# A change to a kernel

A Trainium2 kernel in raw Bass. Each change is traced through the code before it is run; then its result is given, and at the end why.

## The inputs

From the reference program:

~~~python
D_MODEL = 2048
BATCH = 1
SEQ = 256
DEPTH = 2
W_CONV = D_MODEL // 2
HEAD_DIM = 64
N_Q_HEADS = (D_MODEL // 2) // HEAD_DIM
N_KV_HEADS = N_Q_HEADS // 4
GQA_GROUP = N_Q_HEADS // N_KV_HEADS
W_ATT = N_Q_HEADS * HEAD_DIM
W_KV = N_KV_HEADS * HEAD_DIM
W_MIX = W_CONV + W_ATT
IN_SPLITS = [W_CONV, W_CONV, W_CONV, W_ATT, W_KV, W_KV, W_ATT]
W_IN = sum(IN_SPLITS)
CONV_WIDTH = 31
CONV_PAD = CONV_WIDTH // 2
WINDOW = 128
BLK = 128
NUM_BUCKETS = 32
MAX_DISTANCE = 128
PLE_DIM = 256
EPS = 1e-6
NEG = -1e30
DEPTH_2 = 1
D_MIX = D_MODEL
RWKV_HEAD = 64
RWKV_WIDTH = D_MIX // 2
RWKV_HEADS = RWKV_WIDTH // RWKV_HEAD
DECAY_LORA = 64
AAA_LORA = 64
GATE_LORA = 160
GN_EPS = 64e-5
QK_NOPE = 128
QK_ROPE = 64
V_HEAD = 128
MLA_WIDTH = D_MIX - RWKV_WIDTH
MLA_HEADS = MLA_WIDTH // V_HEAD
Q_LORA = 512
KV_LORA = 512
ROPE_THETA = 10000.0
Q_BLOCK = 128
D_FF = 5632
CONV_W = 3
NORM_EPS = 1e-6
NEG_INF = -1e30
D_IN = sum(IN_SPLITS_2)
_drawn_inputs = setup_inputs
def setup_inputs(seed=0):
    out = dict(first_inputs(seed))
    for name, value in second_inputs(seed + 1).items():
        if name != "x":
            out[name + "_2"] = value
    return out
def setup_inputs(seed=0):
    import zlib
    import numpy as np
    out = dict(_drawn_inputs(seed))
    spreads = {}
    factors = {'norm_g': 4.811,
     'conv_b': 3.686,
     'cln_g': 6.134,
     'cln_b': 7.198,
     'sink': 8.0,
     'pe_g': 3.612,
     'rwkv_w2_2': 32.399,
     'rwkv_k_k_2': 15.575,
     'rwkv_gn_w_2': 11.149,
     'rwkv_gn_b_2': 31.183,
     'mla_q_norm_g_2': 8.0,
     'mla_kv_norm_g_2': 5.586,
     'ffn_conv_b_2': 19.193,
     'rwkv_k_a_2': 3.38,
     'ffn_norm_g_2': 5.172}
    for name, (base, spread) in spreads.items():
        noise = np.random.default_rng([zlib.crc32(name.encode()), seed]).standard_normal(out[name].shape)
        drawn = base * np.exp(spread * noise) if base else spread * noise
        out[name] = jnp.asarray(drawn.astype(out[name].dtype))
    for name, factor in factors.items():
        out[name] = (out[name] * factor).astype(out[name].dtype)
    return out
~~~

## The kernel

This version passes the check below. Parts that the changes do not touch are left out, as marked.

~~~python
import numpy as np
from contextlib import ExitStack
import concourse.bass as bass
from concourse import mybir
F32 = mybir.dt.float32
F32R = mybir.dt.float32r
I32 = mybir.dt.int32
ALU = mybir.AluOpType
ACT = mybir.ActivationFunctionType
AX = mybir.AxisListType
P = 128
D = 2048
T = 256
KB = D // P
DEPTH = 2
HEADS, KV_HEADS, DH = 16, 4, 64
# ... lines 17 to 47 left out
    at = 0
# ... lines 49 to 61 left out
        self.sem = ctx.enter_context(nc.semaphore(name))
# ... lines 63 to 69 left out
        now.sem, now.base = self.sem, self.base
# ... lines 71 to 105 left out
def program(nc, xT, pT, weights, params, sinks, rel_bias, lora, positions, consts, onehot, band_mask, masks, inv_freq, table, chunk_mats, out):
    ctx = ExitStack()
    with ctx:
        word = 0
        def place(name, shape, dtype=F32, at=None):
            nonlocal word
            n = int(np.prod(shape[1:]))
            n = (n + 7) // 8 * 8
            if at is None:
                at, word = word, word + n
            assert 4 * (at + n) <= room, (name, at + n, room // 4)
            return nc.alloc_sbuf_tensor_at(name, list(shape), dtype, offset=base + 4 * at)
# ... lines 118 to 125 left out
        ones = place("ones", [P, P])
# ... lines 127 to 143 left out
        arena = word
        arena_n = room // 4 - arena
        ps = ctx.enter_context(nc.psum_tensor("ps", [P, 8, 512], F32))
# ... lines 147 to 162 left out
        def spread(x, n, at=1):
# ... lines 164 to 167 left out
        def sp_unit(sp, u0, j, i=0):
            sp.wait_ge(mm_done.sem, 4 * i + (u0 + j + 1))
            load_unit(sp, u0 + j + RING, None if isinstance(i, int) and i == 0 else 4 * i + (u0 + j + RING))
        def act_split(act, u0, j, i=0):
# ... lines 172 to 174 left out
        def dve_split(v_, u0, j, i=0, width=UNIT):
# ... lines 176 to 179 left out
        def pool_split(pool, u0, j, i=0):
# ... lines 181 to 200 left out
        def act_cross(act, u0, j, i, b, read, bank=None):
# ... lines 202 to 205 left out
        def pe_unit(pe, u0, j, i, op, kb=KB, k0=0, start=True, stop=True, bank=None, need=1, ready=None, wide=False, order=None, free=False, within=None, filler=None):
            u = u0 + j
            pe.wait_ge(lo_done.sem, 4 * i + (u + 1))
            if not free and (need == 1 or start):
                pe.wait_ge(ev_done.sem, 4 * i + (u + 2 - need))
            b = u % 2 if bank is None else bank
            for n, k in enumerate(order or range(kb)):
                if within is not None and n == within[0]:
                    within[1]()
                if filler is not None:
                    keep_running(pe, u, *filler(k))
                if ready is not None:
                    pe.wait_ge(*ready(k0 + k + 1))
                if wide:
                    mm = both_halves(pe, u, b, k * P, op, k0 + k, start and n == 0, stop and n == kb - 1)
                else:
                    mm = products(pe, u, ps[:, b, 0:T], k * P, op, k0 + k, start and n == 0, stop and n == kb - 1)
            mm.then_inc(mm_done.sem, 1)
# ... lines 224 to 227 left out
        def units(eng, u0, n, body, chain=None, per=0, head=0):
# ... lines 229 to 270 left out
        rb = place("rb", [BUCKETS, HEADS], at=arena)
        oh = place("oh", [BUCKETS, 512], at=arena + 16)
        bm = place("bm", [HEADS, 512], at=arena + 528)
# ... lines 274 to 280 left out
        def prologue():
            block = Stage()
            @block.sync
            def _(sp):
# ... lines 285 to 298 left out
                for dst, src in ((ones[:, :], consts[1, :, :]), (ident[:, :], consts[0, :, :]), (head_ones[:, :], consts[2, :, :]),
# ... lines 300 to 305 left out
            def _(act):
# ... lines 307 to 331 left out
                for q in range(4):
                    act.activation(quarters(sqs[0], q), quarters(hT, q), ACT.Square).then_inc(sq_in.sem, 1)
# ... lines 334 to 352 left out
                        ins.then_inc(lo_done.sem, 1)
                    else:
                        ins.then_inc(half_lo.sem, 1)
                low_half(0, 0)
                for k in range(KB):
                    if k == KB // 4:
                        low_half(0, 1)
                    v.wait_ge(*hi_new(k + 1))
                    v.scalar_tensor_tensor(opnd[1][:, k, T:2 * T], hT[:, k, :], g[:, k:k + 1], opnd[1][:, k, 0:T].bitcast(F32),
                                           ALU.mult, ALU.subtract).then_inc(x_lo.sem, 1)
                low_half(1, 0)
                low_half(1, 1)
                split(2)
                link = dve_chain.start(v)
                total = quarters(sqs[0], 0)
                for q in range(1, 4):
                    v.wait_ge(*sq_in(q + 1))
                    link(v.tensor_tensor(total, total, quarters(sqs[0], q), ALU.add))
                link(v.tensor_tensor(total[:, 0:2, :], total[:, 0:2, :], total[:, 2:4, :], ALU.add))
                v.tensor_tensor(ssq[:, :], total[:, 0, :], total[:, 1, :], ALU.add).then_inc(x_sum.sem, 1)
                link.end()
                split(3)
                v.wait_ge(*table_mm(1))
                v.tensor_tensor(tb[:, :], ps[0:HEADS, 2, :], bm[:, :], ALU.add).then_inc(table_sb.sem, 1)
            @block.gpsimd
            def _(pool):
                pool.memset(small[:, 2:3], 0.0).then_inc(sq_done.sem, 1)
            sq_done.passed(1)
            return block
        def stat_here(mean=0):
            return [x.ahead(n) for x, n in ((stat_mm, 1), (stat_ms, mean), (stat_rt, 1), (rs_done, 1))]
        def stat_pe(pe, stat, bank=7):
            pe.matmul(ps[:, bank, 0:T], ones[:, :], ssq[:, :], start=True, stop=True).then_inc(stat[0].sem, 1)
        def stat_dve(v, stat):
            v.wait_ge(*stat[2](1))
            v.reciprocal(rs[:, :], sq[:, :]).then_inc(stat[3].sem, 1)
            v.wait_ge(*stat[3](1))
        def stat_act(act, stat, bank=7):
            act.wait_ge(*stat[0](1))
            act.activation(sq[:, :], ps[:, bank, 0:T], ACT.Sqrt, scale=1.0 / D, bias=small[:, 7:8]).then_inc(stat[2].sem, 1)
        SLOTS = [("val", 0), ("glu", 0), ("v", 0), ("v", 1), ("k", 0), ("k", 1), ("val", 1), ("glu", 1)]
        for g in range(6):
            SLOTS += [("q", g), ("bz", g), ("val", g + 2), ("glu", g + 2)]
        SLOTS += [("q", 6), ("bz", 6), ("q", 7), ("bz", 7)] + [("az", c) for c in range(CB)]
        GATED = [m for m, (kind, n) in enumerate(SLOTS) if kind in ("glu", "bz", "az")]
        PAIRS = HEADS // 2
        taps_in_part = (8, 8, 8, 7)
        a_in = place("a_in", [P, T + 2 * PAD], at=arena)
        q_s = place("q_s", [P, 2, T], at=arena + 576)
        k_s = place("k_s", [P, 2, T], at=arena + 1088)
# ... lines 403 to 408 stand in the diff
        bz_s = place("bz_s", [P, 3, T], at=arena + 8192)
        sm = place("sm", [P, 4, T + 1], at=arena + 8960)
        v_tok = place("v_tok", [P, 2, KV_HEADS * DH], at=arena + 9992)
        p_hl = place("p_hl", [P, PE_KB, 2 * T], F32R, at=arena + 10504)
        p_in = place("p_in", [P, PE_KB, T], at=arena + 11528)
        att_probsT = [place(f"probsT{x}", [P, 8, P], at=area + x * KB * 2 * T) for x in range(2)]
        att_keysT = [place(f"keysT{x}", [P, KV_HEADS, T], at=area + x * KB * 2 * T + 8 * P) for x in range(2)]
        fr_counts = {"p_in": 16, "p_hi": 1, "p_lo": 1, "gate": 24, "gated": 24, "y_first": 1, "sum_first": 1, "y_sum": 1,
# ... lines 417 to 423 stand in the diff
        ml, wi, ch, no = {}, {}, {}, {}
        gs = {n: sig("gate_" + n) for n in ("g_hi", "g_lo", "g_rows", "w_hi", "stack", "stack_end")}
        def reuse_front_semaphores():
            over = iter(fr_sigs.values())
            for signals, names in ((ml, ("scores", "biased", "exps", "normed", "probsT", "probsT_read", "outT", "stored", "inverse")),
                                   (wi, ("tok", "tok_read", "sc", "masked", "G", "G_read", "aq", "aq_read", "ry", "ry_read", "mn", "mn_read", "ends", "held")),
                                   (ch, ("state", "next", "y", "y_read", "mla_hi", "mla_lo", "g", "g_read", "shift")),
                                   (no, ("lora", "sq", "ln", "rstd", "gated", "hi", "lo"))):
                for n in names:
                    signals[n] = next(over).ahead(0)
        bias_ins = [sig(f"bias_in{x}") for x in range(2)]
        def phase_front(l, u0, op, nxt, ready=None, summed=None):
            conv_w = par_of("conv_w", l).rearrange("p (c k) -> p c k", k=TAPS + 1)
            g, b = par_of("cln_g", l), par_of("cln_b", l)
            sink = sink_b[:, l * HEADS:(l + 1) * HEADS]
            probsT, keysT = att_probsT[l % 2], att_keysT[l % 2]
            stat = stat_here()
            fr = {n: x.ahead(fr_counts[n]) for n, x in fr_sigs.items()}
            bias_in = [x.ahead(16 * 4) for x in bias_ins]
            th = (t1, t3)
            halves = (t2, t3)
            read = cross_read.ahead(36)
            fin_bank = (5, 3)
            e_bank = (2, 0, 1, 2, 0, 1, 2, 4)
            ahead = 1 if l == 0 else 0
            def bank_of(m):
                return (4, 3)[m - 2] if l == 0 and m in (2, 3) else (u0 + m) % 2
            stage = Stage()
            stage.fr = fr
            def operand_ready(n):
                return fr["w_lo"](n) if n <= CB else fr["lo"](n - CB)
            stage.written = operand_ready
            @stage.sync
            def _(sp):
                def bias(h):
                    if h >= 2:
                        sp.wait_ge(*fr["biased"](h - 1))
                    row = table[2 * h:2 * h + 2, 0, :]
                    hankel = bass.AP(tensor=row.tensor, offset=row.offset + 1, ap=[[1, P], [512 * P, 2], [1, BAND]])
                    sp.dma_start(bias_t[:, h % 2, :, :], hankel).then_inc(bias_in[h % 2].sem, 16)
                for m in range(46):
                    sp_unit(sp, u0, m)
                    if m == 1:
                        if l:
                            sp.wait_ge(*ready(KB))
                        sp.dma_start(p_in[:, :, :], pT[l, :, :, :].rearrange("k p t -> p k t")).then_inc(fr["p_in"].sem, 16)
                    if m == 2:
                        if l == 0:
                            sp.wait_ge(*table_sb(1))
                            sp.dma_start(table[:, 0, :], tb[:, :]).then_inc(table_out.sem, 16)
# ... lines 474 to 480 left out
                    if m % 4 == 0 and 2 <= h < PAIRS:
                        bias(h)
            @stage.scalar
            def _(act):
# ... lines 485 to 495 left out
                def exps(h):
# ... lines 497 to 503 left out
                    if h + 1 < PAIRS:
# ... lines 505 to 513 left out
                        act.wait_ge(*table_out(16))
                    act.wait_ge(*fr["mixed"](h + 1))
                    act.activation(nxt[:, CB + h, 0:T], ps[:, 7, 0:T], ACT.Copy).then_inc(fr["hi"].sem, 1)
                def affine(f):
                    y = ps[:, fin_bank[f % 2], 0:T]
                    if f == 0:
                        act.wait_ge(*fr["scaled"](1))
                    if f >= 2:
                        act.wait_ge(*fr["w_lo"](f - 1))
                    act.activation(y, y_ln[:, f, :], ACT.Identity, scale=g[:, f:f + 1], bias=b[:, f:f + 1]).then_inc(fr["affine"].sem, 1)
                    act.wait_ge(*fr["affine"](f + 1))
                    act.activation(th[f % 2][:, 0:T], y, ACT.Tanh, scale=0.5).then_inc(fr["th"].sem, 1)
                def conv_high(f):
                    if f == 0:
                        act.wait_ge(*fr["out"](PAIRS))
                    act.wait_ge(*fr["w"](f + 1))
                    act.activation(nxt[:, f, 0:T], ps[:, fin_bank[f % 2], T:2 * T], ACT.Copy).then_inc(fr["w_hi"].sem, 1)
                def even(n):
                    act.wait_ge(*fr["e_even"](n // 2 + 1))
                    return act.activation(e_raw[:, 2 * n:2 * n + 2, :], ps[:, e_bank[n], :], ACT.Copy, scale=0.5)
                for m in range(46):
                    if m == 44:
                        even(0).then_inc(fr["even_read"].sem, 1)
                    if m >= 3 * ahead:
                        act_split(act, u0, m)
                    if m == 0:
                        if l == 0:
                            act_split(act, u0, 2)
                        stat_act(act, stat)
                    if m == 3:
                        act.wait_ge(*fr["p_in"](16))
                        act.activation(p_hl[:, :, 0:T], p_in[:, :, :], ACT.Copy).then_inc(fr["p_hi"].sem, 1)
                    if m == 7:
                        act.wait_ge(ev_done.sem, u0 + SLOTS.index(("k", 1)) + 3)
                        for x in range(2):
                            for e in range(2):
                                ins = act.activation(keysT[DH * e:DH * e + DH, x:x + 3:2, :], k_s[DH * x:DH * x + DH, :, :], ACT.Copy)
                        ins.then_inc(fr["k_read"].sem, 1)
                    if m == 8:
                        act.wait_ge(*fr["tok"](1))
                        act.activation(v_tok[:, :, :], ps[:, 2, :], ACT.Copy).then_inc(fr["v_read"].sem, 1)
                        put_sink(0)
                        act.wait_ge(*fr["y_first"](1))
                        act.activation(ps[:, 7, T:2 * T], y_ln[:, 0, :], ACT.Copy).then_inc(fr["sum_first"].sem, 1)
                    h, x = (m - 9) // 4, (m - 9) % 4
                    if x == 2 and 0 <= h < PAIRS:
                        exps(h)
                    if x == 0 and h == PAIRS:
                        probs(h - 1)
                    if x == 2 and 1 <= h <= PAIRS:
# ... lines 564 to 573 stand in the diff
                    if m < 36:
                        act.wait_ge(mm_done.sem, u0 + m + 1)
                        if m >= 2:
                            act.wait_ge(ev_done.sem, u0 + m + 1)
                        act.activation(halves[m % 2][:, 0:T], ps[:, bank_of(m), T:2 * T], ACT.Copy).then_inc(read.sem, 1)
                    if x == 3 and 0 <= h < PAIRS - 1:
                        probs(h)
                    if m in GATED:
                        gate(m)
                    if m == 40:
                        act.wait_ge(*fr["var"](1))
                        act.activation(t2[:, 0:T], t2[:, 0:T], ACT.Sqrt).then_inc(fr["dev"].sem, 1)
                    if m == 44:
                        even(2).then_inc(fr["even_read"].sem, 1)
                    if 41 <= m < 45:
                        affine(2 * (m - 41))
                        affine(2 * (m - 41) + 1)
                    if m == 44:
                        even(4).then_inc(ev_done.sem, 1)
                    if m == 45:
                        even(6).then_inc(fr["even_read"].sem, 1)
                        act.wait_ge(*fr["odd_read"](3))
                        act.activation(small[:, 5:6], small[:, 5:6], ACT.Copy).then_inc(ev_done.sem, 1)
            @stage.vector
            def _(v):
                link = dve_chain.start(v)
                if l == 0:
                    v.wait_ge(*table_sb(1))
                    v.memset(small[:, 5:6], 0.0)
                link(v.memset(a_in[:, 0:PAD], 0.0))
                link(v.memset(a_in[:, PAD + T:2 * PAD + T], 0.0))
                stat_dve(v, stat)
                def evict(m):
                    kind, n = SLOTS[m]
                    src = ps[:, (u0 + m) % 2, 0:T]
                    if m < 36:
                        v.wait_ge(*read(m + 1))
                        v.wait_ge(ev_done.sem, u0 + m + 2)
                        src = ps[:, 5, T:2 * T]
                        link(v.tensor_tensor(src, ps[:, bank_of(m), 0:T], halves[m % 2][:, 0:T], ALU.add))
                    else:
                        v.wait_ge(mm_done.sem, u0 + m + 1)
                        v.wait_ge(*fr["gate"](GATED.index(m - 1) + 1))
                        src = ps[:, 6, T:2 * T]
                        link(add_halves(v, (u0 + m) % 2, src))
                    if kind == "val":
                        ins = v.scalar_tensor_tensor(t0[:, 0:T], src, 0.5, rs[:, :], ALU.mult, ALU.mult)
                    else:
                        dst = {"glu": t1[:, 0:T], "v": v_s[:, n % 2, :], "k": k_s[:, n % 2, :], "q": q_s[:, n % 2, :], "bz": bz_s[:, n % 3, :],
# ... lines 623 to 633 left out
                def conv(part, cc):
                    y = ps[:, 5, 0:T]
                    k0 = sum(taps_in_part[:part])
                    for k in range(k0, k0 + taps_in_part[part]):
# ... lines 638 to 642 left out
                        else:
                            ins = v.scalar_tensor_tensor(y_ln[:, cc, :], taps, w, y, ALU.mult, ALU.add)
# ... lines 645 to 653 left out
                            if cc < CB - 1:
                                link(v.tensor_tensor(ps[:, 7, T:2 * T], ps[:, 7, T:2 * T], y_ln[:, cc, :], ALU.add))
                            else:
                                v.tensor_tensor(y_sum[:, :], ps[:, 7, T:2 * T], y_ln[:, cc, :], ALU.add).then_inc(fr["y_sum"].sem, 1)
# ... lines 658 to 676 left out
                    link(v.reciprocal(s[:, 24:28], s[:, 12:16]))
                    v.tensor_tensor(sm[:, :, 0:T], sm[:, :, 0:T], spread(s[:, 24:28], T, 2), ALU.mult).then_inc(fr["normed"].sem, 1)
                def mixed(h):
                    v.wait_ge(*fr["out"](h + 1))
                    v.wait_ge(*fr["gated"](GATED.index(SLOTS.index(("bz", h))) + 1))
                    if h:
                        v.wait_ge(*fr["lo"](h))
                    v.scalar_tensor_tensor(ps[:, 7, 0:T], ps[:, 4, T:2 * T], 0.5, bz_s[:, h % 3, :], ALU.mult, ALU.mult).then_inc(fr["mixed"].sem, 1)
                def low_part(h):
                    v.wait_ge(*fr["hi"](h + 1))
                    v.tensor_tensor(nxt[:, CB + h, T:2 * T], ps[:, 7, 0:T], nxt[:, CB + h, 0:T].bitcast(F32), ALU.subtract).then_inc(fr["lo"].sem, 1)
                def product(f):
                    bank = fin_bank[f % 2]
                    v.wait_ge(*fr["th"](f + 1))
                    v.scalar_tensor_tensor(ps[:, bank, 0:T], th[f % 2][:, 0:T], 1.0, ps[:, bank, 0:T], ALU.add, ALU.mult).then_inc(fr["once"].sem, 1)
                    v.wait_ge(*fr["once"](f + 1))
                    v.wait_ge(*fr["gated"](GATED.index(SLOTS.index(("az", f))) + 1))
                    v.scalar_tensor_tensor(ps[:, bank, T:2 * T], ps[:, bank, 0:T], 0.25, az[:, f, :], ALU.mult, ALU.mult).then_inc(fr["w"].sem, 1)
                def conv_low(f):
                    v.wait_ge(*fr["w_hi"](f + 1))
                    v.tensor_tensor(nxt[:, f, T:2 * T], ps[:, fin_bank[f % 2], T:2 * T], nxt[:, f, 0:T].bitcast(F32), ALU.subtract).then_inc(fr["w_lo"].sem, 1)
                def odd(n):
                    if n % 4 == 3:
                        v.wait_ge(mm_done.sem, u0 + 44 + n // 4 + 1)
                    else:
                        v.wait_ge(*fr["e_odd"](n // 4 + 1))
                    v.tensor_scalar(e_raw[:, 2 * n:2 * n + 2, :], ps[:, e_bank[n], :].rearrange("p (c t) -> p c t", c=2), 0.5, None, ALU.mult).then_inc(fr["odd_read"].sem, 1)
                for m in range(44):
                    evict(m)
                    if m and m - 1 in GATED and SLOTS[m - 1][0] != "glu":
                        gated(m - 1)
                    h, x = (m - 10) // 4, (m - 10) % 4
                    if x == 0 and 0 <= h < PAIRS:
                        biased(h)
                    if x == 1 and 0 <= h < PAIRS:
                        normed(h)
                    if x == 0 and 1 <= h <= PAIRS:
                        mixed(h - 1)
                    if x == 2 and 1 <= h <= PAIRS:
                        low_part(h - 1)
                    if m == 6:
                        v.wait_ge(*fr["p_hi"](1))
                        v.tensor_tensor(p_hl[:, :, T:2 * T], p_in[:, :, :], p_hl[:, :, 0:T].bitcast(F32), ALU.subtract).then_inc(fr["p_lo"].sem, 1)
                    if 2 <= m < 6:
                        conv(m - 2, 0)
                    if 8 <= m < 36:
                        conv(m % 4, m // 4 - 1)
                    if SLOTS[m][0] == "glu":
                        gated(m)
# ... lines 726 to 733 stand in the diff
                        v.reciprocal(ps[:, 5, 0:T], t2[:, 0:T]).then_inc(fr["inv"].sem, 1)
                        v.wait_ge(*fr["inv"](1))
                        v.tensor_tensor(y_ln[:, :, :], y_ln[:, :, :], spread(ps[:, 5, 0:T], CB), ALU.mult).then_inc(fr["scaled"].sem, 1)
                    if m >= 42:
                        conv_low(2 * (m - 42))
                        conv_low(2 * (m - 42) + 1)
                    if m >= 41:
                        product(2 * (m - 41))
                        product(2 * (m - 41) + 1)
                gated(43)
                odd(1)
                conv_low(4)
                conv_low(5)
                odd(3)
                product(6)
                product(7)
                v.wait_ge(lo_done.sem, u0 + 44 + LEAD)
                dve_split(v, u0, 44)
                low_part(PAIRS - 1)
                conv_low(6)
                conv_low(7)
                odd(5)
                odd(7)
                dve_split(v, u0, 45)
                link.end()
            @stage.gpsimd
            def _(pool):
                lows = 2 if l == 0 else 0
                pool.wait_ge(lo_done.sem, u0 + LEAD + lows)
                for m in range(lows, 4):
                    pool_split(pool, u0, m)
                units(pool, u0 + 4, 40, lambda j, i, m: pool_split(pool, u0 + 4, j, i))
            @stage.tensor
            def _(pe):
                def scores(h):
                    pe.wait_ge(ev_done.sem, u0 + SLOTS.index(("q", h)) + 3)
                    if h == 0:
                        pe.wait_ge(*fr["k_read"](1))
                        pe.wait_ge(*fr["v_read"](1))
                    for qb in range(2):
                        for e in range(2):
                            r = slice(DH * e, DH * e + DH)
                            mm = pe.matmul(ps[:, 2 + e, qb * T:qb * T + T], q_s[r, h % 2, qb * P:qb * P + P], keysT[r, h // 2, :], start=True, stop=True)
                    mm.then_inc(fr["scores"].sem, 1)
                def transposes(h):
                    pe.wait_ge(*fr["normed"](h + 1))
                    for x in range(4):
                        for kb in range(2):
                            y = 2 * x + kb
                            mm = pe.transpose(ps[:, 2 + y // 4, (y % 4) * P:(y % 4) * P + P], sm[:, x, kb * P:kb * P + P], ident[:, :])
                    mm.then_inc(fr["probsT"].sem, 1)
                def values(h):
                    pe.wait_ge(*fr["probsT_read"](h + 1))
                    if h:
                        pe.wait_ge(*fr["mixed"](h))
                    for kb in range(2):
                        for e in range(2):
# ... lines 791 to 803 stand in the diff
                    for u in (u0, u0 + 1):
                        pe.wait_ge(*half_lo(u - u0 + 1))
                        for k in range(KB):
                            if k == KB // 2:
                                pe.wait_ge(lo_done.sem, u + 1)
                            if u == u0:
                                pe.wait_ge(*x_lo(k + 1))
                            mm = both_halves(pe, u, u % 2, k * P, op, k, k == 0, k == KB - 1)
                        mm.then_inc(mm_done.sem, 1)
                    pe.wait_ge(*loaded(112))
                    pe.matmul(ps[0:HEADS, 2, :], rb[:, :], oh[:, :], start=True, stop=True).then_inc(table_mm.sem, 1)
                    pe.wait_ge(lo_done.sem, u0 + 3)
                    for k in range(KB):
                        if k == 12:
                            pe.wait_ge(*x_sum(1))
                            stat_pe(pe, stat)
                        mm = both_halves(pe, u0 + 2, bank_of(2), k * P, op, k, k == 0, k == KB - 1)
                    mm.then_inc(mm_done.sem, 1)
                    pe_unit(pe, u0, 3, 0, op, bank=bank_of(3), wide=True, free=True)
                if l == 0:
                    opening()
                def mean():
# ... lines 826 to 832 stand in the diff
                    if m == 6:
                        pe.wait_ge(ev_done.sem, u0 + SLOTS.index(("v", 1)) + 3)
                        for c in range(2):
                            for t in range(2):
                                mm = pe.transpose(ps[:, 2, t * T + c * P:t * T + c * P + P], v_s[:, c, t * P:t * P + P], ident[:, :])
                        mm.then_inc(fr["tok"].sem, 1)
                    h, x = (m - 9) // 4, (m - 9) % 4
                    if x == 0 and 1 <= h <= PAIRS:
                        values(h - 1)
                    if x == 0 and 0 <= h < PAIRS:
# ... lines 843 to 850 stand in the diff
                    if n % 4 == 0:
                        pe.wait_ge(lo_done.sem, u + 1)
                    if n in (1, 2):
                        pe.wait_ge(ev_done.sem, u0 + 41 + n + 3)
                    if n in (3, 5):
                        pe.wait_ge(*fr["even_read"]((n - 1) // 2))
                    if n in (4, 6):
                        pe.wait_ge(*fr["odd_read"](n // 2 - 1))
                    if n == 7:
                        pe.wait_ge(*fr["mixed"](PAIRS))
                    for x in range(2):
                        for k in range(PE_KB):
                            mm = products(pe, u, ps[:, e_bank[n], x * T:x * T + T], ((2 * n + x) % 8 * PE_KB + k) * P, p_hl, k, k == 0, k == PE_KB - 1)
                    if n % 4 == 3:
                        mm.then_inc(mm_done.sem, 1)
                    else:
                        mm.then_inc(fr[("e_even", "e_odd")[n % 2]].sem, 1)
            return stage
        e_raw = place("e_raw", [P, KB, T], at=arena)
        e_sqd, e_sumd = sig("e_sqd"), sig("e_sumd")
        e_sq = place("e_sq", [P, KB, T], at=arena + KB * T)
        sq2 = place("sq2", [P, 2, T], at=arena + 39 * T)
        ssq2 = place("ssq2", [P, 2, T], at=arena + 41 * T)
        in2_gain = place("in2_gain", [P, KB], at=arena + 43 * T + 64)
        sq_new = sig("sq_new")
        def residual_step(v, link, c, add, nxt, gain, new, written, summed):
            h = hT[:, c, :]
            if nxt is None and gain is not None:
                v.wait_ge(summed.sem, summed.base + c)
                v.tensor_tensor(t3[:, 0:T], h, add, ALU.add).then_inc(new.sem, 1)
                v.wait_ge(new.sem, new.base + c + 1)
                link(v.tensor_scalar(h, t3[:, 0:T], gain[:, c, :], None, ALU.mult))
                return
            v.tensor_tensor(h, h, add, ALU.add).then_inc(new.sem, 1)
            v.wait_ge(new.sem, new.base + c + 1)
            if nxt is not None and gain is not None:
                link(v.tensor_scalar(nxt[:, c, 0:T], h, gain[:, c, :], None, ALU.mult))
                v.scalar_tensor_tensor(nxt[:, c, T:2 * T], h, gain[:, c, :], nxt[:, c, 0:T].bitcast(F32), ALU.mult, ALU.subtract).then_inc(written.sem, 1)
            elif nxt is not None:
                link(v.tensor_scalar(nxt[:, c, 0:T], h, 1.0, None, ALU.mult))
                v.tensor_tensor(nxt[:, c, T:2 * T], h, nxt[:, c, 0:T].bitcast(F32), ALU.subtract).then_inc(written.sem, 1)
        nx_done = sig("nx_done")
        def phase_residual(u0, op, nxt, gain=None, gated=False, per_block=1, kb=KB, e_gain=None, e_front=None, squares=0, ready=None, flip=0, wide=False, order=None, early=None):
            n_units = KB * per_block
            if e_gain is not None:
                e_gain = e_gain.rearrange("p (c o) -> p c o", o=1)
                stat = stat_here()
                e_squared, e_summed = e_sqd.ahead(KB), e_sumd.ahead(KB)
            if gain is not None:
# ... lines 900 to 905 left out
            head = 4 if ready is not None else 0
            read = cross_read.ahead(KB) if wide and not gated else None
            added = halves_added.ahead(KB) if wide and gated else None
# ... lines 909 to 914 left out
            def _(act):
                def body(j, i, m):
# ... lines 917 to 923 left out
                    if wide and not gated and (j + 1) % per_block == 0 and not (last4 and m == n_units - 1):
# ... lines 925 to 932 left out
                def square(j, i):
# ... lines 934 to 937 left out
                    if squares == 2:
                        act.activation(sq2[:, 0, :], h, ACT.Square)
                        act.activation(sq2[:, 1, :], h, ACT.Square, scale=second_gain[:, c, :]).then_inc(squared.sem, 1)
                    else:
                        act.activation(sq[:, :], h, ACT.Square).then_inc(squared.sem, 1)
                def e_square(j, i, m):
                    body(j, i, m)
                    for x in range(2):
                        n = 8 * i + 2 * j + x if not isinstance(i, int) else 2 * m + x
                        act.activation(e_sq[:, n, :], e_raw[:, n, :], ACT.Square, scale=2.0).then_inc(e_squared.sem, 1)
# ... lines 948 to 960 left out
            def _(v):
# ... lines 962 to 964 left out
                def body(j, i, m):
# ... lines 966 to 974 left out
                    if (j + 1) % per_block == 0:
# ... lines 976 to 985 left out
                        elif wide and not (last4 and m == n_units - 1):
# ... lines 987 to 995 left out
                steps = (1 if nxt is not None or gain is not None else 0) + (1 if gated or wide else 0)
# ... lines 997 to 1030 left out
            def _(pe):
                def body(j, i, m, within=None):
                    half = j % per_block
                    first, final = half == 0, half == per_block - 1
                    opening = isinstance(i, int) and m < per_block and ready is not None
                    if early is not None and isinstance(i, int):
                        pe_unit(pe, u0, j, i, op, kb=KB // 2, start=False, bank=early[m], need=0, ready=ready if opening else None, wide=True)
                        return
                    pe_unit(pe, u0, j, i, op, kb=kb if per_block == 1 else KB, k0=half * KB, start=first, stop=final,
                            bank=((u0 + j) // per_block + flip) % 2, need=1 if flip and opening else per_block, ready=ready if opening else None, wide=wide and not (last4 and m == n_units - 1), order=order if opening else None, within=within)
# ... lines 1041 to 1054 left out
        uS = place("uS", [P, IN2_UNITS, T], at=arena)
# ... lines 1056 to 1073 left out
        kT = place("kT", [P, 8, T], at=arena + SHIFTED * T)
        spare = arena + IN2_UNITS * T
# ... lines 1076 to 1078 left out
        centre = place("centre", [P, P], at=arena + 24 * T)
# ... lines 1080 to 1096 left out
        mx = {n: sig("mix_" + n) for n in ("lora_in", "mask_in", "prev", "got", "wa", "g", "lora_mm", "lora_t", "sqr", "cs", "exps", "sums", "top", "ln",
                                          "inv", "rk", "ready", "low_mm", "low_got", "low_out", "inst_in", "inst_ps", "solved", "sol_out", "cleared",
# ... lines 1099 to 1109 left out
        def phase_mix(u0, op, ready, summed):
# ... lines 1111 to 1148 left out
            def _(act):
# ... lines 1150 to 1159 left out
                def key_square(n):
# ... lines 1161 to 1163 left out
                    act.activation(k_sq[:, 0:T], k_[:, n, :], ACT.Square, scale=par_of("k_k")[:, n:n + 1]).then_inc(mx["sqr"].sem, 1)
                def decays(n):
                    act.wait_ge(*mx["cs"](n + 1))
                    if n:
                        act.wait_ge(*mx["ready"](n))
                    act.activation(e_pos[:, :, 1:CH + 1], cs[:, 0:T].rearrange("p (c t) -> p c t", t=CH), ACT.Exp)
                    act.activation(e_neg[:, :], cs[:, 0:T], ACT.Exp, scale=-1.0).then_inc(mx["exps"].sem, 1)
                def key_scale(n):
# ... lines 1172 to 1174 left out
                    act.activation(k_inv[:, :], k_inv[:, :], ACT.Exp, scale=-0.5).then_inc(mx["inv"].sem, 1)
# ... lines 1176 to 1204 left out
                for j in range(IN2_UNITS):
# ... lines 1206 to 1225 left out
                    if j == 31:
                        act.wait_ge(ev_done.sem, u0 + 30 + 3)
                        act.wait_ge(*mx["ready"](RW_B))
                        act.activation(sqm_kv[:, :, :], latent[:, 0:4, :], ACT.Square).then_inc(mx["lat_sq"].sem, 1)
# ... lines 1230 to 1241 left out
                act.activation(sqm_q[:, :, :], latent[:, 4:8, :], ACT.Square).then_inc(mx["lat_sq"].sem, 1)
# ... lines 1243 to 1286 left out
            def _(v):
# ... lines 1288 to 1334 left out
                def keys(n):
                    v.wait_ge(*mx["inv"](n + 1))
# ... lines 1337 to 1346 left out
                def scaled(n):
# ... lines 1348 to 1351 left out
                    v.scalar_tensor_tensor(chunks, chunks, -1.0, e_pos[:, :, 0:CH], ALU.mult, ALU.mult).then_inc(mx["ready"].sem, 1)
# ... lines 1353 to 1393 left out
                for j in range(SHIFTED):
# ... lines 1395 to 1413 left out
                    if j >= 3 and part == 1:
                        key_norm(n)
                        if n:
                            scaled(n - 1)
# ... lines 1418 to 1422 left out
                scaled(RW_B - 1)
# ... lines 1424 to 1486 left out
            def _(pe):
# ... lines 1488 to 1505 left out
                def lower_pe(n):
                    pe.wait_ge(*mx["ready"](n + 1))
# ... lines 1508 to 1515 left out
                def latent_sums(x):
                    b, src = (2, sqm_kv) if x == 0 else (lat_bank[0], sqm_q)
                    pe.wait_ge(*mx["lat_sq"](x + 1))
                    for c in range(4):
                        mm = pe.matmul(ps[:, b, 0:T], ones[:, :], src[:, c, :], start=c == 0, stop=c == 3)
                    mm.then_inc(mx["lat_mm"].sem, 1)
                def root_sums():
                    pe.wait_ge(*summed(KB))
                    pe.matmul(ps[:, 7, 0:T], ones[:, :], ssq2[:, 0, :], start=True, stop=True)
                    pe.matmul(ps[:, 7, T:2 * T], ones[:, :], ssq2[:, 1, :], start=True, stop=True).then_inc(stat[0].sem, 1)
                for j in range(IN2_UNITS):
                    pe_unit(pe, u0, j, 0, op, ready=ready if j == 0 else None, bank=bank_of(j), free=j == 2, within=(6, root_sums) if j == 1 else None)
# ... lines 1528 to 1543 left out
                for m in range(UP_UNITS):
# ... lines 1545 to 1571 left out
                    pe.matmul(ps[:, dummy, 0:1], ones[:, :], ones[:, 0:1], start=True, stop=True).then_inc(mm_done.sem, 1)
# ... lines 1573 to 1593 left out
        def phase_mixers(u_next, op):
# ... lines 1595 to 1776 left out
            def _(act):
# ... lines 1778 to 1782 left out
                def scaled(h):
# ... lines 1784 to 1833 left out
                for s in range(RW_B):
# ... lines 1835 to 1846 left out
                    scaled(s)
# ... lines 1848 to 1940 left out
        lora_g = place("lora_g", [P, 2, 1024], at=arena + SHIFTED * T)
        gw_lo = place("gw_lo", [P, 1024], F32R, at=arena + SHIFTED * T)
        gw_hi = place("gw_hi", [P, 1024], F32R, at=spare2 + 320)
        g_hi = place("g_hi", [P, T], F32R, at=spare2 + 64)
        g_lo = place("g_lo", [P, T], F32R, at=arena + 25 * T)
# ... lines 1946 to 1954 left out
        def phase_chain(u_next, op):
# ... lines 1956 to 1962 left out
            def _(act):
# ... lines 1964 to 1966 left out
                for x in range(RW_B // 2):
                    if x == RW_B // 2 - 1:
                        act.wait_ge(*ch["y_read"](3))
                        act.activation(half(sq_, 0), half(kk, 0), ACT.Square).then_inc(no["sq"].sem, 1)
# ... lines 1971 to 2050 left out
        def phase_norm(u_next, op):
# ... lines 2052 to 2067 left out
            def _(act):
                act.wait_ge(*ch["y_read"](NCH - 1))
                act.activation(half(sq_, 1), half(kk, 1), ACT.Square).then_inc(no["sq"].sem, 1)
# ... lines 2071 to 2101 left out
        def phase_ffn_up(u0, blocks, c0, op, ready=None, summed=None):
# ... lines 2103 to 2105 left out
            stat = stat_here() if ready is not None else None
# ... lines 2107 to 2113 left out
            def _(act):
                def body(j, i, m):
                    act_split(act, u0, j, i)
                    if ready is not None and isinstance(i, int) and m == 0:
# ... lines 2118 to 2124 left out
            def _(v):
                link = dve_chain.start(v)
                link(v.memset(t0[:, 0:2], 0.0))
                def body(j, i, m):
# ... lines 2129 to 2131 left out
                    if ready is not None and isinstance(i, int) and m == 0:
# ... lines 2133 to 2152 left out
            def _(pe):
                def body(j, i, m):
                    first = isinstance(i, int) and m == 0
                    pe_unit(pe, u0, j, i, op, need=2 if first and ready is None else 1, ready=ready if first else None, wide=True)
                    if first and ready is not None:
# ... lines 2158 to 2161 left out
        tail = {n: sig("tail_" + n) for n in ("turned", "factor", "scaled")}
        y_tok = place("y_tok", [P, 2, 1024], at=area)
        def phase_out(summed, squared):
            parts = ((8, 9), (9, 10), (10, 12), (12, 14), (14, 16))
            stat, new = stat_here(), h_new.ahead(len(parts))
            turned, factor, scaled = (tail[n].ahead(m) for n, m in (("turned", 4), ("factor", 1), ("scaled", 4)))
            stage = Stage()
            @stage.tensor
            def _(pe):
# ... lines 2171 to 2174 left out
                def root_sums(src, first):
                    for x in range(2):
                        mm = pe.matmul(ps[:, 6 + x, 0:1], src[:, x * P:x * P + P], ones[:, 0:1], start=first, stop=not first)
# ... lines 2178 to 2191 left out
            def _(act):
# ... lines 2193 to 2195 left out
                for x in range(2):
                    for q in range(2):
                        act.wait_ge(*turned(2 * x + q + 1))
                        act.activation(y_tok[:, x, 512 * q:512 * q + 512], ps[:, 2 + 2 * x + q, :], ACT.Copy, scale=st[:, 0, 2 + x:3 + x]).then_inc(scaled.sem, 1)
# ... lines 2200 to 2207 left out
            def _(sp):
                def store_turned(n):
                    sp.wait_ge(*scaled(n + 1))
# ... lines 2211 to 2227 left out
        ready = summed = None
        stages = [prologue()]
        for l in range(DEPTH):
            cur = 1 - l % 2
            front = phase_front(l, u, opnd[cur], opnd[1 - cur], ready, summed)
# ... lines 2233 to 2235 left out
            mixed = phase_residual(u, opnd[1 - cur], opnd[cur], e_gain=par_of("pe_g", l), e_front=front.fr, wide=True, ready=front.written,
                                   order=[8, 9, 10, 11, 12, 13, 14, 0, 1, 2, 3, 4, 5, 6, 7, 15])
            u += 16
            gated = phase_residual(u, opnd[cur], opnd[1 - cur], in2_gain if last else par_of("norm_g", l + 1), gated=True,
                                   squares=1 + last, ready=mixed.written, wide=True)
            u += 16
            stages += [mixed, gated]
            ready, summed = gated.written, gated.summed
        stages += [phase_mix(u, opnd[1], ready, summed)]
# ... lines 2245 to 2248 left out
        mixed = phase_residual(u, opnd[1], opnd[0], par_of("ffn_g"), squares=1, wide=True, ready=normed.written, early=early_bank)
# ... lines 2250 to 2252 left out
        down = phase_residual(u, act_hl, None, per_block=2, ready=up.written, flip=1, wide=True)
# ... lines 2254 to 2256 left out
        down2 = phase_residual(u, act_hl, None, par_of("final_g2"), kb=FF_CHUNKS[1], squares=1, ready=up2.written, wide=True)
# ... lines 2258 to 2275 left out
def _lay_out(x):
    units = np.zeros((NU, P, UNIT), np.float32)
    at = 0
# ... lines 2279 to 2345 left out
    inv = (np.float32(10000.0) ** (-np.arange(half, dtype=np.float32) / np.float32(half))).astype(np.float32)
    return {
# ... lines 2348 to 2353 left out
        "inv_freq": np.stack([np.tile(inv, 4), np.tile(np.repeat(np.float32([-1, 1]), half), 2)], 1),
# ... lines 2355 to 2384 left out
~~~

## The check

Each version is built for the chip and then run in the instruction-level simulator with its race detector on. The run must end, and the outputs must be finite and agree with the reference within bounds. A version can fail by a data race, a semaphore race, a deadlock, NaN or inf, wrong values, a read of memory that it has not written, or a refusal by the build. The simulator fills memory that was never written with NaN and refuses most reads of bytes that still belong to an earlier tile. The race detector takes semaphore waits and drains, with what follows from them, as order. Queue order serves between TensorE's matmuls and transposes, except in the row-tile case below; on another engine it does not order a compute instruction's write after an earlier compute instruction's read, whatever the distance. It also counts as data races, when nothing orders them, two engines on one PSUM bank and 32-partition quadrant, reads included; two matmuls from different row tiles of one tiling mode into one bank and quadrant; and two Pool instructions in which different Q7 cores both read or both write the same 16 partitions, the cores being counted from each operand's start partition. A wait on an engine's compute instruction covers its earlier compute instructions. Most reads of SBUF or PSUM bytes last written under another tensor's name are refused, padding included.

## Change 1, to the kernel above

~~~diff
--- before.py
+++ after.py
@@ -403,6 +403,7 @@
         v_s = place("v_s", [P, 2, T], at=arena + 1600)
         y_sq = place("y_sq", [P, 4, T], at=arena + 1088)
         y_sum = place("y_sum", [P, T], at=arena + 11528)
+        y_sq2 = place("y_sq2", [P, 2, T], at=arena + 11528 + T)
         bias_t = place("bias_t", [P, 2, 2, BAND], at=arena + 2112)
         y_ln = place("y_ln", [P, CB, T], at=arena + 4096)
         az = place("az", [P, CB, T], at=arena + 6144)
@@ -417,7 +418,7 @@
                      "tok": 1, "v_read": 1, "k_read": 1,
                      "sink": 8, "scores": 8, "biased": 8, "top": 8, "neg": 8, "exps": 8, "probsT": 8, "probsT_read": 8,
                      "out": 8, "normed": 8, "mixed": 8, "hi": 8, "lo": 8,
-                     "mean": 1, "centred": 1, "y_sq": 2, "var_mm": 2, "var": 1, "dev": 1, "inv": 1, "scaled": 1,
+                     "mean": 1, "centred": 1, "y_sq": 3, "y_var": 1, "var_mm": 1, "var": 1, "dev": 1, "inv": 1, "scaled": 1,
                      "affine": 8, "th": 8, "once": 8, "w": 8, "w_hi": 8, "w_lo": 8,
                      "e_even": 4, "e_odd": 2, "even_read": 3, "odd_read": 4}
         fr_sigs = {n: sig("fr_" + n) for n in fr_counts}
@@ -564,10 +565,10 @@
                         high(h - 1)
                     if m == 38:
                         act.wait_ge(*fr["centred"](1))
+                        act.wait_ge(*fr["out"](PAIRS - 1))
+                        act.activation(ps[:, 4:6, 0:T], y_ln[:, 4:6, :], ACT.Square).then_inc(fr["y_sq"].sem, 1)
                         act.activation(y_sq[:, :, :], y_ln[:, 0:4, :], ACT.Square).then_inc(fr["y_sq"].sem, 1)
-                    if m == 39:
-                        act.wait_ge(*fr["var_mm"](1))
-                        act.activation(y_sq[:, :, :], y_ln[:, 4:8, :], ACT.Square).then_inc(fr["y_sq"].sem, 1)
+                        act.activation(y_sq2[:, :, :], y_ln[:, 6:8, :], ACT.Square).then_inc(fr["y_sq"].sem, 1)
                     if 42 <= m:
                         conv_high(2 * (m - 42))
                         conv_high(2 * (m - 42) + 1)
@@ -726,8 +727,13 @@
                     if m == 37:
                         v.wait_ge(*fr["mean"](1))
                         v.scalar_tensor_tensor(y_ln[:, :, :], spread(ps[:, 5, 0:T], CB), -1.0 / (CB * P), y_ln[:, :, :], ALU.mult, ALU.add).then_inc(fr["centred"].sem, 1)
+                        v.wait_ge(*fr["y_sq"](2))
+                        for x in range(2):
+                            link(v.tensor_tensor(ps[:, 4:6, 0:T], ps[:, 4:6, 0:T], y_sq[:, 2 * x:2 * x + 2, :], ALU.add))
+                        v.wait_ge(*fr["y_sq"](3))
+                        v.tensor_tensor(y_sq2[:, :, :], ps[:, 4:6, 0:T], y_sq2[:, :, :], ALU.add).then_inc(fr["y_var"].sem, 1)
                     if m == 39:
-                        v.wait_ge(*fr["var_mm"](2))
+                        v.wait_ge(*fr["var_mm"](1))
                         v.tensor_scalar(t2[:, 0:T], ps[:, 5, T:2 * T], 1.0 / (CB * P), EPS, ALU.mult, ALU.add).then_inc(fr["var"].sem, 1)
                     if m == 40:
                         v.wait_ge(*fr["dev"](1))
@@ -791,13 +797,10 @@
                             mm = pe.matmul(ps[DH * e:DH * e + DH, 4, T:2 * T], v_tok[:, kb, DH * (h // 2):DH * (h // 2) + DH],
                                            probsT[:, 4 * e + kb:4 * e + kb + 3:2, :], start=kb == 0, stop=kb == 1)
                     mm.then_inc(fr["out"].sem, 1)
-                def variance(x):
-                    pe.wait_ge(*fr["y_sq"](x + 1))
-                    for c in range(4):
-                        mm = pe.matmul(ps[:, 5, T:2 * T], ones[:, :], y_sq[:, c, :], start=x == 0 and c == 0, stop=x == 1 and c == 3)
-                    mm.then_inc(fr["var_mm"].sem, 1)
-                def first_variance():
-                    variance(0)
+                def variance():
+                    pe.wait_ge(*fr["y_var"](1))
+                    pe.matmul(ps[:, 5, T:2 * T], ones[:, :], y_sq2[:, 0, :], start=True, stop=False)
+                    pe.matmul(ps[:, 5, T:2 * T], ones[:, :], y_sq2[:, 1, :], start=False, stop=True).then_inc(fr["var_mm"].sem, 1)
                 def opening():
                     pe.wait_ge(*half_hi(1))
                     keep_running(pe, u0, 4, 7)
@@ -826,7 +829,7 @@
                     pe.wait_ge(*fr["y_sum"](1))
                     pe.matmul(ps[:, 5, 0:T], ones[:, :], y_sum[:, :], start=True, stop=True).then_inc(fr["mean"].sem, 1)
                 for m in range(4 * ahead, 44):
-                    pe_unit(pe, u0, m, 0, op, ready=ready if m == 0 else None, wide=True, within={37: (9, mean), 39: (2, first_variance)}.get(m))
+                    pe_unit(pe, u0, m, 0, op, ready=ready if m == 0 else None, wide=True, within={37: (9, mean), 39: (6, variance)}.get(m))
                     if m == 0:
                         pe.wait_ge(*summed(KB))
                         stat_pe(pe, stat)
@@ -843,8 +846,6 @@
                         scores(h)
                     if x == 3 and 0 <= h < PAIRS:
                         transposes(h)
-                    if m == 39:
-                        variance(1)
                 pe.wait_ge(*fr["p_lo"](1))
                 for n in range(KB // 2):
                     u = u0 + 44 + n // 4
~~~

### Trace

1. Hunks in order.
- Placement: adds `y_sq2` [P,2,T] at arena+11784 (11528+256), ending at 12296.
- `fr_counts`: `y_sq` 2→3, `var_mm` 2→1, new `y_var` 1, so one more semaphore.
- ACT m=38: waits `centred`(1) and `out`(7); squares blocks 4–5 into `ps[:, 4:6, 0:T]`, 0–3 into `y_sq`, 6–7 into `y_sq2`. The m=39 block, with its `var_mm`(1) wait, goes.
- DVE m=37: two linked adds in banks 4–5, then one add into `y_sq2`. At m=39 `var_mm`(1) replaces (2).
- PE: `variance()` is two matmuls into `ps[:, 5, T:2T]`, inside unit 39 at n=6; the call after unit 39 goes.

2. Placement. PLE_DIM 256 makes PE_KB 2, so `p_in` is 11528..12040 and `y_sum` 11528..11784. `y_sq2` misses `y_sum`, covers half of `p_in`, and reaches 256 words past it. Is `p_in` still live? It is read by ACT at m=3 (`p_hi`) and by DVE at m=6 after `p_hi`(1). ACT's write at m=38 follows `centred`, a DVE instruction after m=6, so both reads are ordered. Layer 1's DMA into `p_in` waits on `ready(KB)` of the gated residual, downstream of `var` and of all the variance work. No printed front tensor starts in 12040..12296; the growth is 1 KiB, and the room total cannot be formed.

3. Names. `y_sq2` is written by ACT in full (`[:, :, :]`, blocks 6 and 7), then rewritten by DVE in full, then read by PE, all under `y_sq2`. `y_sq` at 1088..2112 lies over `k_s` and `v_s`; ACT writes all four blocks before DVE reads them. The last readers of `k_s`/`v_s` were at m=7 (ACT) and m=6 (PE, `tok`), long ordered before `centred`.

4. Counts. ACT increments `y_sq` three times from one in-order queue; DVE waits for 2, then 3. `y_var` and `var_mm` each get one increment, matching `ahead`. The new entry shifts which front semaphores `reuse_front_semaphores` hands out; it asks for 9+14+9+6 = 38 names, and the dictionary only became longer. Bases come from `ahead(0)`, so stale counts are carried. Whether the semaphores still suffice cannot be summed from the printed lines.

5. Deadlock? DVE at m=37 waits for ACT's m=38 work. ACT reaches it after `gate(37)`, whose evicted value would come from `evict(37)`, earlier in DVE's same trip. ACT then needs `centred`, issued before DVE's wait, and `out`(7). `out`(7) comes from `values(6)`: x=0, h=7 gives PE m=37. It waits `probsT_read`(7) and `mixed`(6). The first is `probs(6)` at ACT m=36, the second `mixed(5)` at DVE m=34. The probabilities need `normed(6)` at DVE m=35 and the transposes at PE m=36. PE unit 37 needs `y_sum`, finished by conv part 3 of block 7 at DVE m=35. None of these waits on DVE's second half of m=37.

6. The other direction: ACT's `gate(38)` stands after the squares in trip 38, so it may wait for `evict(38)` freely. DVE's `evict(38)` wants gate(37), from ACT's trip 37. PE at unit 39, n=6 waits `y_var`(1) from DVE m=37; its own entry needs `ev_done` u0+40, evict(37), which precedes the DVE wait. DVE m=39 waits mm_done for unit 39 in `evict(39)` and then `var_mm`(1), whose matmul is inside that unit. The circle stays open. The bodies of `act_split` and `gate` are left out.

7. Bank 4 conflict between ACT and PE? `values(6)` is complete by `out`(7). The next PE write there is `values(7)` at m=41, which waits `probsT_read`(8), issued by ACT at m=41 after the squares, and `mixed`(7). `mixed(6)` is DVE m=38, after the adds. Both orders therefore cover the new accesses to bank 4. The e-unit in bank 4 (n=7) comes later and waits `mixed`(PAIRS).

8. Bank 4 between ACT and DVE: DVE's earlier read was `mixed(5)` at m=34, covered by `centred`. DVE's next access is the add after `y_sq`(2), which covers ACT's PSUM square. ACT's third square runs beside the adds but reads and writes only SBUF. `mixed(6)` reads columns T:2T, which the new writes spare.

9. Bank 5: the mean result in columns 0:T was read by the centring instruction, and ACT overwrites it after `centred`. The old evict use of T:2T stopped at m=35. PE's variance write follows `y_var`, the last DVE touch; until `var_mm`(1), DVE's printed work is in banks 4, 6, 7, 2–3 and the unit banks. ACT's affine into bank 5 waits `scaled`. No overlap remains in the printed lines.

10. Same-engine hazards on DVE. Both adds on the PSUM pair are wrapped in `link`, the same means by which `residual_step` orders a write before its read. They also close the reads of `y_sq` before DVE's later `odd(3)` writes e_raw words 1536..2048. ACT's `even(2)`, words 1024..1536, follows `var`(1), so the DVE reads precede it. The in-place add has identical in and out patterns.

11. Operand rules. Each DVE add has one PSUM input and one SBUF input; the Trainium skill's PSUM page forbids only two from PSUM. Outputs are fp32, at partition 0. The two-bank ACT write is [P,2,256] against [P,2,256]. The matmul output is 256 columns in one bank.

12. Values: blocks (4,5)+(0,1)+(2,3)+(6,7) give two partial sums, and the two `ones` matmuls add them over partitions with start then accumulate, adjacent on the PE queue. All eight blocks enter once. The interrupted unit accumulates in bank 0 or 1, so the start flag, which per the Trainium skill's PSUM page clears only its own bank's bits, leaves it intact.

13. Removed `var_mm`(1) wait on ACT guarded the rewrite of `y_sq` under PE's read; that rewrite is gone. ACT's later `t2` use waits `var`(1).

14. Weighing: no fault was reached. The riskiest access is ACT's square into bank 4, shared with the attention output; `act.wait_ge(*fr["out"](PAIRS - 1))` closes it in front, and `pe.wait_ge(*fr["mixed"](h))` in `values` closes it behind. What stays unseen is the space and semaphore totals and the omitted gate code. The forecast is a pass.

Verdict before the run: it passes the check (chance of passing: 85 in 100).

### Result

The version passed the check.

## Why change 1 passed

A near version failed with a data race:

~~~text
PsumBankConflict: PSUM bank conflict (core 0): Activation WRITE(ps) and the earlier PE WRITE(ps) both use PSUM bank 4, partitions 0-31, and nothing orders them: the earlier instruction is PE instruction #1338 and engine Activation is only synchronized with PE instructions through #1335.
Prior Instruction I-10819 :  PE Matmult out=[dt.float32@ps_set+2304:[[4096, 64], [1, 256]]] in=[dt.float32@probsT0_93_set+128:[[1024, 128], [256, 2], [1, 128]], dt.float32@v_tok_90_set+448:[[512, 128], [1, 64]]] start_tensor_calc=False stop_tensor_calc=True tile_size=(128, 64) tile_position=(0, 0) 
[cut]
~~~

From that version to this one:

~~~diff
--- before.py
+++ after.py
@@ -566,4 +566,5 @@
                     if m == 38:
                         act.wait_ge(*fr["centred"](1))
+                        act.wait_ge(*fr["out"](PAIRS - 1))
                         act.activation(ps[:, 4:6, 0:T], y_ln[:, 4:6, :], ACT.Square).then_inc(fr["y_sq"].sem, 1)
                         act.activation(y_sq[:, :, :], y_ln[:, 0:4, :], ACT.Square).then_inc(fr["y_sq"].sem, 1)
~~~

The riskiest place is ACT's new square at m=38 into `ps[:, 4:6, 0:T]`. It shares bank 4 with the attention output `ps[DH * e:DH * e + DH, 4, T:2 * T]`. `centred` does not order the two. The mean matmul runs inside PE unit 37 (`37: (9, mean)`), while `values(6)` is issued after that unit, so `centred` can arrive while those products are still to come.

`act.wait_ge(*fr["out"](PAIRS - 1))` closes this: count 7 is the last matmul of `values(6)`. Behind it, `values(7)` at m=41 waits for `mixed`(7), which DVE issues at m=38 after its adds on bank 4.

The near version lacks only that wait. Its message names a PE write at ps+2304 (bank 4, column 256), read from `probsT0`, and an ACT write; ACT is synchronized only through #1335, the PE instruction being #1338. The `v_tok` offset 448 is 256 + 192, so kb=1 and `h // 2` = 3. That is likely `values(6)`, since `values(7)` needs `probs(7)` from ACT's trip 41.

The deciding rule, stated by the Trainium skill's PSUM page and applied by the message, which names only the bank and the partitions, is that different columns of one bank and quadrant still conflict between engines.

On a chip. No chip run of this version is shown, and a pass in the simulator leaves that open.

The trace in hindsight. The forecast was right. Step 7 decided it: it found `out`(7) in front and `mixed`(7) behind the bank 4 square, though it did not say that `centred` alone falls short.

Step 4 is false in "9+14+9+6 = 38 names": the last tuple has 7 (`lora`, `sq`, `ln`, `rstd`, `gated`, `hi`, `lo`), so 39. The conclusion there stands, since the dictionary only grew.

The space and semaphore totals that steps 2 and 4 left open are settled by the pass, as are the left-out `gate` and `act_split` bodies of step 6.

To carry over. When an engine gains a write to a PSUM bank that PE also uses, even in other columns, check that its wait covers the last PE write to that bank and quadrant. A wait that follows from an earlier PE instruction does not cover matmuls issued after it.
